# A change to a kernel

A Trainium2 kernel in Tile. Each change is traced through the code before it is run; then its result is given, and at the end why.

## The inputs

From the reference program:

~~~python
D_MODEL = 1024
BATCH = 1
SEQ = 256
DEPTH = 2
MIX_WIDTH = D_MODEL
GDN_HEADS = 4
GDN_HEAD_DIM = 128
GDN_WIDTH = GDN_HEADS * GDN_HEAD_DIM
GDN_CONV = 4
GDN_CHUNK = 64
NSA_HEADS = 8
NSA_KV_HEADS = 2
NSA_HEAD_DIM = 64
NSA_WIDTH = NSA_HEADS * NSA_HEAD_DIM
NSA_KV_WIDTH = NSA_KV_HEADS * NSA_HEAD_DIM
CMP_LEN = 32
CMP_STRIDE = 16
CMP_HIDDEN = 2 * NSA_HEAD_DIM
SEL_BLOCK = 64
N_SELECT = 16
WINDOW = 512
Q_BLOCK = 128
ROPE_THETA = 500000.0
ROT_DIM = NSA_HEAD_DIM // 4
D_FF = 2816
N_ADA = 9
NORM_EPS = 1e-6
IN_SIZES = (3 * GDN_WIDTH, GDN_WIDTH, GDN_HEADS, GDN_HEADS,
            NSA_WIDTH, NSA_KV_WIDTH, NSA_KV_WIDTH, NSA_KV_WIDTH,
            NSA_KV_WIDTH, NSA_KV_WIDTH, NSA_KV_WIDTH, 3 * NSA_HEADS)
IN_WIDTH = sum(IN_SIZES)
kernel_name = "hybrid_gdn_nsa_macaron_adaln"
~~~

The reference program's inputs, by name, type and shape:

~~~text
x: float32 [1, 256, 1024]
c: float32 [1, 1024]
positions: int32 [1, 256]
ada_w: float32 [2, 1024, 9216]
ada_b: float32 [2, 9216]
norm_g: float32 [2, 3, 1024]
ffn_w_in: float32 [2, 2, 1024, 5632]
ffn_w_out: float32 [2, 2, 2816, 1024]
mix_w_in: float32 [2, 1024, 3360]
gdn_conv_w: float32 [2, 4, 1536]
gdn_a_log: float32 [2, 4]
gdn_dt_bias: float32 [2, 4]
gdn_norm_g: float32 [2, 128]
cmp_pe_k: float32 [2, 32, 64]
cmp_w1_k: float32 [2, 2048, 128]
cmp_w2_k: float32 [2, 128, 64]
cmp_pe_v: float32 [2, 32, 64]
cmp_w1_v: float32 [2, 2048, 128]
cmp_w2_v: float32 [2, 128, 64]
nsa_norm_g: float32 [2, 64]
mix_w_out: float32 [2, 1024, 1024]
final_norm_g: float32 [1024]
~~~

## The kernel

This version passes the check below. Parts that the changes do not touch are left out, as marked.

~~~python
from contextlib import ExitStack
import concourse.bass as bass
import concourse.tile as tile
from concourse import mybir
from concourse._compat import with_exitstack
F32 = mybir.dt.float32
F32R = mybir.dt.float32r
BF16 = mybir.dt.bfloat16
I32 = mybir.dt.int32
U8 = mybir.dt.uint8
AF = mybir.ActivationFunctionType
OP = mybir.AluOpType
AX = mybir.AxisListType
PSUM = bass.MemoryType.PSUM
D = 1024
T = 256
DEPTH = 2
KT = 8
DFF = 2816
NF = 22
INW = 3360
GH = 4
NEG = -1.0e30
EPS = 1e-6
C_ID, C_U, C_W, C_Z, C_BO, C_INV, C_CM, C_LV, C_END = 0, 128, 256, 384, 640, 768, 776, 904, 1032
def const_arrays():
    import numpy as np
    p = np.arange(128)
    c = np.zeros((128, C_END), np.float32)
    c[:, C_ID:C_ID + 128] = np.eye(128)
    c[:, C_U:C_U + 128] = p[:, None] <= p[None, :]
    c[:, C_W:C_W + 128] = p[:, None] > p[None, :]
    c[:, C_Z + 127] = 1.0
    c[:64, C_BO] = 1.0
    c[64:, C_BO + 1] = 1.0
    c[:, C_INV:C_INV + 8] = np.power(np.float32(500000.0), -np.arange(8, dtype=np.float32) * np.float32(0.125))
    n = np.arange(32)
    for b in range(2):
        t = b * 128 + p
        ok = (n[None, :] < 15) & (16 * n[None, :] + 31 <= t[:, None])
        for g in range(2):
            o = C_CM + b * 64 + g * 32
            c[:, o:o + 32] = np.where(ok, 0.0, NEG)
    x = p[:, None] ^ p[None, :]
    lev = np.floor(np.log2(np.maximum(x, 1))) + 1
    c[:, C_LV:C_LV + 128] = lev * np.sign(p[:, None] - p[None, :])
    return c
@with_exitstack
def kernel_body(ctx: ExitStack, tc: tile.TileContext, A: dict, out: bass.AP, dbg=None):
    nc = tc.nc
    V, S, G, PE = nc.vector, nc.scalar, nc.gpsimd, nc.tensor
    dbg = dbg or {}
    cst = ctx.enter_context(tc.tile_pool(name="cst", bufs=1))
    wp = ctx.enter_context(tc.tile_pool(name="wp", bufs=1))
    work = ctx.enter_context(tc.tile_pool(name="work", bufs=1))
    hpool = work
    ps = ctx.enter_context(tc.tile_pool(name="ps", bufs=1, space=PSUM))
    def fr(ap):
        return ap.bitcast(F32)
    def dram(name, off, ap):
        a = A[name]
        return bass.AP(tensor=a.tensor, offset=a.offset + off, ap=ap)
    def acc():
        return ps.tile([128, 512], F32, tag="acc", name="acc", bufs=4)
    def sm():
        return ps.tile([128, 512], F32, tag="sm", name="sm", bufs=4)
    def show(name, ap):
        if name in dbg:
            nc.sync.dma_start(dbg[name], ap)
    CC = cst.tile([128, C_END], F32, name="CC")
    nc.sync.dma_start(CC, A["cst"])
    ident = CC[:, C_ID:C_ID + 128]
    U1 = CC[:, C_U:C_U + 128]
    W1 = CC[:, C_W:C_W + 128]
    BO = CC[:, C_BO:C_BO + 128]
    rt_ = work.tile([128, 4, 128], F32, tag="hh", name="rows")
    rows = [rt_[:, i] for i in range(4)]
    R0 = {"c": (0, 8), "g": (8, 48), "fin": (56, 8), "gdn": (64, 2), "nsa": (66, 4)}
    r0 = rows[0]
    nc.sync.dma_start(r0[0:8], dram("c", 0, [[128, 8], [1, 128]]))
    nc.sync.dma_start(r0[8:56], dram("norm_g", 0, [[128, 48], [1, 128]]))
    nc.sync.dma_start(r0[56:64], dram("final_norm_g", 0, [[128, 8], [1, 128]]))
    nc.sync.dma_start(r0[64:66], dram("gdn_norm_g", 0, [[128, 2], [1, 128]]))
    for g in range(2):
        nc.sync.dma_start(r0[66:68, g * 64:(g + 1) * 64], dram("nsa_norm_g", 0, [[64, 2], [1, 64]]))
    for l in range(DEPTH):
        nc.sync.dma_start(r0[68 + 16 * l:84 + 16 * l], dram("cmp_pe_k", l * 2048, [[128, 16], [1, 128]]))
        nc.sync.dma_start(rows[3][96 + 16 * l:112 + 16 * l], dram("cmp_pe_v", l * 2048, [[128, 16], [1, 128]]))
    for l in range(DEPTH):
        nc.sync.dma_start(rows[1 + l][0:72], dram("ada_b", l * 9 * D, [[128, 72], [1, 128]]))
    nc.sync.dma_start(rows[3][0:96], dram("gdn_conv_w", 0, [[128, 96], [1, 128]]))
    items = []
    def w_item(name, dma, subs):
        items.append(("w", name, dma, subs))
    def a_item(l, p):
        items.append(("a", (l, p), None, None))
    def full(raw, shape, pat):
        n = 1
        for s in shape:
            n *= s
        v = raw[:, :n]
        return v.rearrange(f"p ({pat}) -> p {pat}", **dict(zip(pat.split(), shape)))
    def ffn_in_items(l, i):
        for u in range(11):
            def dma(raw, u=u):
                r = full(raw, (8, 2, 256), "k s c")
                for s in range(2):
                    nc.sync.dma_start(r[:, :, s, :], dram("ffn_w_in", (l * 2 + i) * D * 2 * DFF + s * DFF + u * 256,
                                                [[2 * DFF, 128], [128 * 2 * DFF, 8], [1, 256]]))
            subs = [(lambda raw, j=j: full(raw, (8, 2, 256), "k s c")[:, :, :, j * 128:(j + 1) * 128], (8, 2, 128), "k s c")
                    for j in range(2)]
            w_item(("fi", l, i, u), dma, subs)
    def ffn_out_items(l, i):
        for u in range(4):
            for kh in range(2):
                def dma(raw, u=u, kh=kh):
                    r = full(raw, (11, 256), "k c")
                    nc.sync.dma_start(r, dram("ffn_w_out", (l * 2 + i) * DFF * D + kh * 11 * 128 * D + u * 256,
                                              [[D, 128], [128 * D, 11], [1, 256]]))
                subs = [(lambda raw, j=j: full(raw, (11, 256), "k c")[:, :, j * 128:(j + 1) * 128], (11, 128), "k c")
                        for j in range(2)]
                w_item(("fo", l, i, u, kh), dma, subs)
    def mix_in_items(l):
        def unit(tag, c0, n, by_k):
            def dma(raw):
                nc.sync.dma_start(full(raw, (8, n), "k c"), dram("mix_w_in", l * D * INW + c0,
                                                         [[INW, 128], [128 * INW, 8], [1, n]]))
            if by_k:
                subs = [(lambda raw, j=j: full(raw, (8, n), "k c")[:, 4 * j:4 * j + 4, :], (4, n), "k c") for j in range(2)]
            else:
                subs = [(lambda raw, j=j: full(raw, (8, n), "k c")[:, :, j * n // 2:(j + 1) * n // 2], (8, n // 2), "k c")
                        for j in range(2)]
            w_item((tag, l), dma, subs)
# ... lines 134 to 138 left out
        unit("z", 1536, 512, False)
        def dma(raw):
            r = full(raw, (2, 16, 128), "y k c")
            for y, nm in enumerate("kv"):
                nc.sync.dma_start(r[:, y], dram(f"cmp_w1_{nm}", l * 2048 * 128, [[128, 128], [128 * 128, 16], [1, 128]]))
        items.append(("c", ("cw", l), dma, None))
    def mix_out_items(l):
        for u in range(2):
            def dma(raw, u=u):
                r = full(raw, (8, 512), "k c")
                nc.sync.dma_start(r[:, 0:4], dram("mix_w_out", l * D * D + u * 512, [[D, 128], [128 * D, 4], [1, 512]]))
                for g in range(2):
                    nc.sync.dma_start(r[g * 64:(g + 1) * 64, 4:8],
                                      dram("mix_w_out", l * D * D + (512 + g * 256) * D + u * 512,
                                           [[D, 64], [64 * D, 4], [1, 512]]))
            subs = [(lambda raw, j=j: full(raw, (8, 512), "k c")[:, :, j * 256:(j + 1) * 256], (8, 256), "k c")
                    for j in range(2)]
            w_item(("mo", l, u), dma, subs)
    def build_items():
        nonlocal items
        order = []
        for l in range(DEPTH):
            for f in (lambda: ffn_in_items(l, 0), lambda: ffn_out_items(l, 0), lambda: mix_in_items(l),
                      lambda: mix_out_items(l), lambda: ffn_in_items(l, 1), lambda: ffn_out_items(l, 1)):
                f()
        ws, items = items, []
        for p in range(4):
            a_item(0, p)
        ada = [(0, p) for p in range(4, 18)] + [(1, p) for p in range(18)]
        at = {}
        for n, p in enumerate(ada[:8]):
            at.setdefault(1 + 2 * n, []).append(p)
        for n, p in enumerate(ada[8:14]):
            at.setdefault(18 + n, []).append(p)
        for n, p in enumerate(ada[14:20]):
            at.setdefault(25 + 3 * n, []).append(p)
        for n, p in enumerate(ada[20:]):
            at.setdefault(44 + 2 * n, []).append(p)
        for n, w in enumerate(ws):
            for p in at.pop(n, []):
                a_item(*p)
            items.append(w)
        assert not at
    build_items()
    RAWB, SPB = 3, 2
    st = {"dma": 0, "done": 0, "raw": {}, "made": [], "next": (0, 0), "deferred": []}
    def issue_dma():
        while st["dma"] < len(items) and st["dma"] < st["done"] + RAWB:
            kind, name, dma, _ = items[st["dma"]]
            raw = wp.tile([128, 4096], F32, tag="raw", name="raw", bufs=RAWB)
            if kind != "a":
                dma(raw)
            else:
                l, p = name
                nc.sync.dma_start(full(raw, (8, 512), "k c"), dram("ada_w", l * D * 9 * D + p * 512,
                                                           [[9 * D, 128], [128 * 9 * D, 8], [1, 512]]))
            st["raw"][st["dma"]] = raw
            st["dma"] += 1
    def produce():
        i, j = st["next"]
        issue_dma()
        kind, name, _, subs = items[i]
        if kind == "c":
            st["whole"] = (name, i, st["raw"][i])
            st["next"] = (i + 1, 0)
            return
        raw = st["raw"][i]
        if kind == "a":
            ada_piece(name, raw)
            j = 0
            n = 1
        else:
            view, shape, pat = subs[j]
            hi = wp.tile([128, 2048], F32R, tag="hi", name="hi", bufs=SPB)
            lo = wp.tile([128, 2048], F32R, tag="lo", name="lo", bufs=SPB)
            h, lw = full(hi, shape, pat), full(lo, shape, pat)
            src = view(raw)
            S.activation(h, src, AF.Copy)
            V.tensor_tensor(lw, src, fr(h), op=OP.subtract)
            st["made"].append(((name, j), h, lw))
            n = len(subs)
        if j + 1 < n:
            st["next"] = (i, j + 1)
        else:
            st["next"] = (i + 1, 0)
            del st["raw"][i]
            if "whole" not in st:
                st["done"] = i + 1
            issue_dma()
    def whole(name):
        while "whole" not in st:
            produce()
        assert st["whole"][0] == name
        return st["whole"][2]
    def whole_done():
        i = st.pop("whole")[1]
        st["done"] = st["next"][0]
        issue_dma()
    def more():
        i = st["next"][0]
        return i < len(items) and not ("whole" in st and i >= st["whole"][1] + RAWB)
    def take(name, j):
        while not st["made"]:
            produce()
        key, h, lw = st["made"].pop(0)
        assert key == (name, j), (key, name, j)
        while len(st["made"]) < SPB - 1 and more():
            produce()
        run_deferred()
        return h, lw
    def run_deferred():
        d, st["deferred"] = st["deferred"], []
        for n, f in d:
            if n <= 0:
                f()
            else:
                st["deferred"].append((n - 1, f))
    mod = [cst.tile([128, 72], F32, name=f"mod{l}") for l in range(DEPTH)]
    cond = cst.tile([128, 8], F32, name="cond")
    ncols = cst.tile([128, 100], F32, name="ncols")
    adab = [cst.tile([128, 72], F32, name=f"adab{l}") for l in range(DEPTH)]
    convw = cst.tile([128, 128], F32, name="convw")
    def small_vectors():
        p0 = sm()
        PE.transpose(p0[:, 0:100], r0[0:100, :], ident[0:100, 0:100])
        S.activation(cond, p0[:, 0:8], AF.Silu)
        V.tensor_copy(ncols, p0[:, 0:100])
        p1 = sm()
        for l in range(DEPTH):
            PE.transpose(p1[:, l * 128:l * 128 + 72], rows[1 + l][0:72, :], ident[0:72, 0:72])
        for l in range(DEPTH):
            V.tensor_copy(adab[l], p1[:, l * 128:l * 128 + 72])
        p2 = sm()
        PE.transpose(p2[:, 0:128], rows[3], ident)
        V.tensor_copy(convw, p2[:, 0:128])
    def norm_g(l, i):
        o = 8 + (l * 3 + i) * 8
        return ncols[:, o:o + 8]
    fin_g = ncols[:, 56:64]
    def ada_piece(lp, raw):
        l, p = lp
        r = full(raw, (8, 512), "k c")
        a = wp.tile([128, 512], F32, tag="ada", name="ada", bufs=2)
# ... lines 282 to 284 left out
        def fin():
            q = sm()
            for j in range(4):
                PE.matmul(q[:, 0:128], a[:, j * 128:(j + 1) * 128], CC[:, C_Z + 127 - j:C_Z + 255 - j],
                          start=(j == 0), stop=(j == 3))
            V.tensor_add(mod[l][:, 4 * p:4 * p + 4], q[:, 0:4], adab[l][:, 4 * p:4 * p + 4])
        st["deferred"].append((1, fin))
    xT = cst.tile([128, KT, T], F32, name="xT")
    ones = cst.tile([128, 128], F32, name="ones")
    V.memset(ones, 1.0)
    half = cst.tile([128, 8], F32, name="half")
    V.memset(half, -0.5)
    halfp = cst.tile([128, 8], F32, name="halfp")
    V.memset(halfp, 0.5)
    identb = cst.tile([128, 128], BF16, name="identb")
    mask_kq = cst.tile([128, 128], BF16, name="mask_kq")
    mask_qk = cst.tile([128, 128], BF16, name="mask_qk")
    cmask = cst.tile([128, 2, 64], BF16, name="cmask")
    LM = cst.tile([128, 2, 7, 128], U8, name="LM")
    def load_x():
        xr = work.tile([128, 2, D], F32, tag="hl", name="xr")
        for b in range(2):
            nc.sync.dma_start(xr[:, b], dram("x", b * 128 * D, [[D, 128], [1, D]]))
        for kk in range(4):
            q = acc()
            for k in range(2):
                for b in range(2):
                    PE.transpose(q[:, k * 256 + b * 128:k * 256 + (b + 1) * 128],
                                 xr[:, b, (2 * kk + k) * 128:(2 * kk + k + 1) * 128], ident)
            V.tensor_copy(xT[:, 2 * kk:2 * kk + 2], q.rearrange("p (k t) -> p k t", k=2))
    nst = {}
    def norm_begin():
        nst["S"] = work.tile([128, T], F32, tag="nS", name="nS")
    def norm_add(m):
        if m == 0:
            S.activation(nst["S"], xT[:, 0], AF.Square)
        else:
            sq = work.tile([128, T], F32, tag="nsq", name="nsq", bufs=2)
            S.activation(sq, xT[:, m], AF.Square)
            V.tensor_add(nst["S"], nst["S"], sq)
    def norm_cols():
        q = sm()
        for b in range(2):
            PE.matmul(q[:, b * 128:(b + 1) * 128], nst["S"][:, b * 128:(b + 1) * 128], ones, start=True, stop=True)
        v = work.tile([128, 2], F32, tag="nv", name="nv", bufs=2)
        V.tensor_scalar(v, q[:, 0:256:128], 1.0 / D, EPS, op0=OP.mult, op1=OP.add)
        r = work.tile([128, 2], F32, tag="nr", name="nr", bufs=2)
        G.tensor_tensor(r, v, half[:, 0:2], op=OP.pow)
        return r
    def norm_modulate(l, i):
        mc = mod[l][:, i * 24:(i + 1) * 24]
        am = work.tile([128, 8], F32, tag="am", name="am", bufs=2)
        V.scalar_tensor_tensor(am, mc[:, 8:16], 1.0, norm_g(l, i), op0=OP.add, op1=OP.mult)
        r = norm_cols()
        q = sm()
        for b in range(2):
            PE.matmul(q[:, b * 128:(b + 1) * 128], r[:, b:b + 1].to_broadcast([128, 128]), ident, start=True, stop=True)
        hh = work.tile([128, KT, T], F32R, tag="hh", name="hh")
        hl = work.tile([128, KT, T], F32R, tag="hl", name="hl")
        for k in range(KT):
            t = work.tile([128, T], F32, tag="nsq", name="nt", bufs=2)
            V.tensor_tensor(t, xT[:, k], q[:, 0:256], op=OP.mult)
            v = work.tile([128, T], F32, tag="nvv", name="nvv", bufs=2)
            V.tensor_scalar(v, t, am[:, k:k + 1], mc[:, k:k + 1], op0=OP.mult, op1=OP.add)
            S.activation(hh[:, k], v, AF.Copy)
            V.tensor_tensor(hl[:, k], v, fr(hh[:, k]), op=OP.subtract)
        return hh, hl
    def split_mm(o, wh, wl, xh, xl, first, last):
        PE.matmul(o, wh, xh, start=first, stop=False)
        PE.matmul(o, wh, xl, start=False, stop=False)
        PE.matmul(o, wl, xh, start=False, stop=last)
    def ffn(l, i):
        hh, hl = norm_modulate(l, 2 * i)
        with tc.tile_pool(name="ffp", bufs=1) as fp:
            ffn_body(l, i, hh, hl, fp)
    def ffn_body(l, i, hh, hl, work):
        n = 2 * i
        ah = work.tile([128, NF, T], F32R, tag="ah", name="ah")
        al = work.tile([128, NF, T], F32R, tag="al", name="al")
        for u in range(11):
            for j in range(2):
                wh, wl = take(("fi", l, i, u), j)
                q = acc()
                for s in range(2):
                    o = q[:, s * 256:(s + 1) * 256]
                    for k in range(KT):
                        split_mm(o, wh[:, k, s], wl[:, k, s], hh[:, k], hl[:, k], k == 0, k == KT - 1)
                f = 2 * u + j
                sg = work.tile([128, T], F32, tag="sg", name="sg", bufs=2)
                S.activation(sg, q[:, 0:256], AF.Silu)
                av = work.tile([128, T], F32, tag="av", name="av", bufs=2)
                V.tensor_tensor(av, sg, q[:, 256:512], op=OP.mult)
                S.activation(ah[:, f], av, AF.Copy)
                V.tensor_tensor(al[:, f], av, fr(ah[:, f]), op=OP.subtract)
        gate = work.tile([128, 8], F32, tag="gate", name="gate", bufs=2)
        V.tensor_scalar(gate, mod[l][:, n * 24 + 16:n * 24 + 24], 0.5, None, op0=OP.mult)
        norm_begin()
        for u in range(4):
            qs = [acc(), acc()]
            for kh in range(2):
                for j in range(2):
                    wh, wl = take(("fo", l, i, u, kh), j)
                    for k in range(11):
                        f = kh * 11 + k
                        split_mm(qs[j][:, 0:256], wh[:, k], wl[:, k], ah[:, f], al[:, f], f == 0, f == NF - 1)
            for j in range(2):
                m = 2 * u + j
                V.scalar_tensor_tensor(xT[:, m], qs[j][:, 0:256], gate[:, m:m + 1], xT[:, m], op0=OP.mult, op1=OP.add)
                norm_add(m)
    CS = cst.tile([128, 2, 16], F32, name="CS")
    SN = cst.tile([128, 2, 16], F32, name="SN")
    gl = cst.tile([128, DEPTH, 2, 4], F32, name="gl")
    def mix_consts():
        for s in range(7):
            for a in range(2):
                V.tensor_scalar(LM[:, a, s], CC[:, C_LV:C_LV + 128], float((s + 1) * (1 - 2 * a)), None, op0=OP.is_equal)
        for l in range(DEPTH):
            nc.sync.dma_start(gl[:, l, 0], dram("gdn_a_log", l * 4, [[0, 128], [1, 4]]))
            nc.sync.dma_start(gl[:, l, 1], dram("gdn_dt_bias", l * 4, [[0, 128], [1, 4]]))
        pi = cst.tile([128, 2], I32, name="pi")
        nc.sync.dma_start(pi, dram("positions", 0, [[1, 128], [128, 2]]))
        V.tensor_copy(identb, ident)
        V.tensor_scalar(mask_kq, W1, NEG, None, op0=OP.mult)
        up = cst.tile([128, 128], F32, name="up")
        V.tensor_sub(up, U1, ident)
        V.tensor_scalar(mask_qk, up, NEG, None, op0=OP.mult)
        V.tensor_copy(cmask, CC[:, C_CM:C_CM + 128].rearrange("p (b c) -> p b c", b=2))
        pf = cst.tile([128, 2], F32, name="pf")
        V.tensor_copy(pf, pi)
        ang = cst.tile([128, 2, 16], F32, name="ang")
        inv = CC[:, C_INV:C_INV + 8]
        for b in range(2):
            V.tensor_scalar(ang[:, b, 0:8], inv, pf[:, b:b + 1], None, op0=OP.mult)
            V.tensor_copy(ang[:, b, 8:16], ang[:, b, 0:8])
        n = cst.tile([128, 2, 16], F32, name="angn")
        big = 12582912.0
        V.tensor_scalar(n, ang, 0.15915494309189535, None, op0=OP.mult)
        V.tensor_scalar(n[:, :, 8:16], n[:, :, 8:16], 0.25, None, op0=OP.add)
        V.tensor_scalar(n, n, big, None, op0=OP.add)
        V.tensor_scalar(n, n, big, None, op0=OP.subtract)
        import numpy as np
        c1 = 6.28125
        c2 = float(np.float32(int((2 * np.pi - c1) * 2 ** 18) / 2 ** 18))
        c3 = float(np.float32(2 * np.pi - c1 - c2))
        for c in (c1, c2, c3):
            V.scalar_tensor_tensor(ang, n, -c, ang, op0=OP.mult, op1=OP.add)
        V.tensor_scalar(ang[:, :, 8:16], ang[:, :, 8:16], float(np.float32(np.pi / 2)), None, op0=OP.add)
        lim = 3.1415925
        V.tensor_scalar(ang, ang, lim, -lim, op0=OP.min, op1=OP.max)
        sc = cst.tile([128, 2, 16], F32, name="sc")
        S.activation(sc, ang, AF.Sin)
        for b in range(2):
            for h in range(2):
                V.tensor_copy(CS[:, b, 8 * h:8 * h + 8], sc[:, b, 8:16])
            V.tensor_scalar(SN[:, b, 0:8], sc[:, b, 0:8], -1.0, None, op0=OP.mult)
            V.tensor_copy(SN[:, b, 8:16], sc[:, b, 0:8])
    def token_mix(l):
        hh, hl = norm_modulate(l, 1)
        with tc.tile_pool(name="mxp", bufs=1) as mp:
            y = mix_body(l, hh, hl, mp)
        mix_out(l, *y)
    def mix_body(l, hh, hl, work):
        outer = hpool
        M = {}
        w2 = work.tile([128, 2, 64], F32, tag="w2", name="w2")
        for nm in "kv":
            nc.sync.dma_start(w2[:, "kv".index(nm)], dram(f"cmp_w2_{nm}", l * 128 * 64, [[64, 128], [1, 64]]))
        ba = work.tile([128, 2, 8], F32, tag="ba", name="ba")
        qn = work.tile([128, 2, 4, 2, 64], F32, tag="qn", name="qn")
        kn = work.tile([128, 2, 4, 2, 64], F32, tag="kn", name="kn")
        vp = work.tile([128, 2, 2, 2, 128], F32, tag="vp", name="vp")
        gr = work.tile([128, 2, 8, 3], F32, tag="gr", name="gr")
        G.memset(vp, 0.0)
        qkv = work.tile([128, 12, T], F32, tag="qkv", name="qkv")
        sz = work.tile([128, 4, T], F32, tag="sz", name="sz")
        def ytiles():
            if "y" not in M:
                M["y"] = (outer.tile([128, KT, T], F32R, tag="hh", name="yh"), outer.tile([128, KT, T], F32R, tag="hl", name="yl"))
            return M["y"]
        def nat(tag, n):
            qs = [acc(), acc()]
            for j in range(2):
                wh, wl = take((tag, l), j)
                for b in range(2):
                    t = slice(b * 128, (b + 1) * 128)
                    for k in range(4):
                        split_mm_nat(qs[b][:, :n], hh[:, 4 * j + k, t], hl[:, 4 * j + k, t], wh[:, k], wl[:, k],
                                     j == 0 and k == 0, j == 1 and k == 3)
            return qs
        def split_mm_nat(o, xh, xl, wh, wl, first, last):
            PE.matmul(o, xh, wh, start=first, stop=False)
            PE.matmul(o, xh, wl, start=False, stop=False)
            PE.matmul(o, xl, wh, start=False, stop=last)
        def proj_t(tag, j):
            wh, wl = take((tag, l), j)
            q = acc()
            for c in range(2):
                o = q[:, c * 256:(c + 1) * 256]
                for k in range(KT):
                    cs = slice(c * 128, (c + 1) * 128)
                    split_mm(o, wh[:, k, cs], wl[:, k, cs], hh[:, k], hl[:, k], k == 0, k == KT - 1)
            return q
        def main():
# ... lines 488 to 494 left out
            for u in range(3):
                for j in range(2):
                    q = proj_t(f"qkv{u}", j)
                    for c in range(2):
                        m = 4 * u + 2 * j + c
                        cx = work.tile([128, T + 3], F32, tag="cx", name="cx", bufs=2)
# ... lines 501 to 530 left out
        beta = work.tile([128, 2, 4], F32, tag="beta", name="beta")
        gg = work.tile([128, 2, 4], F32, tag="gg", name="gg")
        def small(name):
            return work.tile([128, 2, 4], F32, tag="s_" + name, name=name)
        def beta_g():
# ... lines 536 to 539 left out
            nea = work.tile([128, 4], F32, tag="s_nea", name="nea")
# ... lines 541 to 560 left out
            V.scalar_tensor_tensor(gg, p, -1.0, nea[:, None, :].to_broadcast([128, 2, 4]), op0=OP.mult, op1=OP.mult)
        def bc(ap, n):
            return ap[:, :, None].to_broadcast([ap.shape[0], ap.shape[1], n])
        def gdn():
# ... lines 565 to 567 left out
            def sums(src, o):
                sq = work.tile([128, 4, T], F32, tag="gm", name="sq")
                S.activation(sq, src, AF.Square)
                for b in range(2):
                    q = sm()
                    for h in range(4):
                        PE.matmul(q[:, h * 128:(h + 1) * 128], sq[:, h, b * 128:(b + 1) * 128], ones, start=True, stop=True)
                    V.tensor_scalar(o[:, b], q[:, 0:512:128], EPS, None, op0=OP.add)
# ... lines 576 to 587 left out
            gm = work.tile([128, 2, 4, 128], F32, tag="gm", name="gm")
            for b in range(2):
                V.tensor_tensor(gm[:, b], U1[:, None, :].to_broadcast([128, 4, 128]), bc(gg[:, b], 128), op=OP.mult)
            dec = work.tile([128, 4, 3, 128], F32, tag="dec", name="dec")
# ... lines 592 to 602 left out
            NT = work.tile([128, 2, 4, 128], F32, tag="NT", name="NT")
            MT = work.tile([128, 4, 128], F32, tag="MT", name="MT")
            AT = dec.rearrange("p h c t -> p h (c t)")
# ... lines 606 to 616 left out
            vs = work.tile([128, 2, 4, 128], F32, tag="vs", name="vs")
# ... lines 618 to 623 left out
            TVP = work.tile([128, 3, 2, 4, 128], F32, tag="qkv", name="TVP")
            Tt, Vt, Pt = TVP[:, 0], TVP[:, 1], TVP[:, 2]
            def lm(a, s):
                return LM[:, a, s][:, None, :].to_broadcast([128, 4, 128])
# ... lines 628 to 657 left out
            uu = work.tile([128, 2, 4, 128], F32, tag="NT", name="uu")
# ... lines 659 to 675 left out
            osq = work.tile([128, 4, T], F32, tag="gm", name="osq")
# ... lines 677 to 710 left out
        def nsa():
            while not M.get("nat"):
                yield "wait"
            ge = work.tile([128, 2, 8, 3], F32, tag="ge", name="ge")
# ... lines 715 to 717 left out
            t1 = work.tile([128, 2, 8, 16], F32, tag="rt1", name="rt1")
            t2 = work.tile([128, 2, 8, 16], F32, tag="rt2", name="rt2")
            def rope(x, nh, b):
                c = CS[:, b][:, None, :].to_broadcast([128, nh, 16])
                s1 = SN[:, b, 0:8][:, None, :].to_broadcast([128, nh, 8])
                s2 = SN[:, b, 8:16][:, None, :].to_broadcast([128, nh, 8])
                a, d = t1[:, b, 0:nh], t2[:, b, 0:nh]
                V.tensor_tensor(a, x[:, :, 0:16], c, op=OP.mult)
                V.tensor_tensor(d[:, :, 0:8], x[:, :, 8:16], s1, op=OP.mult)
                V.tensor_tensor(d[:, :, 8:16], x[:, :, 0:8], s2, op=OP.mult)
                V.tensor_tensor(x[:, :, 0:16], a, d, op=OP.add)
# ... lines 729 to 733 left out
            qT = work.tile([128, 4, T], F32, tag="qT", name="qT")
# ... lines 735 to 741 left out
            KB = work.tile([128, 2, 2, T], F32, tag="KB", name="KB")
# ... lines 743 to 753 left out
            for kind, pe in ((0, r_pe_k(l)), (1, r_pe_v(l))):
# ... lines 755 to 757 left out
                a = work.tile([128, 2, 128], F32, tag="cA", name="cA")
# ... lines 759 to 761 left out
                blk = work.tile([128, 16, 2, 32], F32, tag="blk", name="blk")
# ... lines 763 to 771 left out
                hd = work.tile([64, 128], F32, tag="hid", name="hid")
# ... lines 773 to 775 left out
                hid[kind] = work.tile([128, 64], F32, tag=f"hT{kind}", name="hT")
# ... lines 777 to 779 left out
            KC = work.tile([128, 64], F32, tag="KC", name="KC")
            G.memset(KC, 0.0)
            VC = work.tile([64, 128], F32, tag="VC", name="VC")
# ... lines 783 to 793 left out
            ptT = work.tile([128, 2, 512], F32, tag="blk", name="ptT")
# ... lines 795 to 798 left out
            for b in range(2):
# ... lines 800 to 804 left out
                mx = work.tile([128, 8], F32, tag="cmx", name="cmx")
# ... lines 806 to 808 left out
                pc = work.tile([128, 8, 32], F32, tag="pc", name="pc")
                V.tensor_tensor(pc, qv, bc(mx, 32), op=OP.subtract)
                S.activation(pc, pc, AF.Exp, scale=scale)
                sc_ = work.tile([128, 8], F32, tag="csm", name="csm")
# ... lines 813 to 822 left out
                pct = work.tile([64, 512], F32, tag="pct", name="pct")
                S.activation(pct, q[0:64], AF.Copy)
                O = ps.tile([128, 512], F32, tag="sm", name="O", bufs=4)
                PE.matmul(O, VC, pct, start=True, stop=False, skip_group_check=True)
                yield
                for r in range(4):
                    banks = [[(0, 0), (1, 0)]] if b == 0 else [[(0, 0), (0, 1)], [(1, 0), (1, 1)]]
                    for bi, parts in enumerate(banks):
                        q = acc()
                        p = work.tile([128, 512], F32, tag="p", name="p", bufs=2)
# ... lines 833 to 842 left out
                        mx = work.tile([128, 4], F32, tag="mx", name="mx", bufs=2)
                        V.tensor_reduce(mx[:, 0:ng], q.rearrange("p (x k) -> p x k", x=ng), axis=AX.X, op=OP.max)
                        V.tensor_scalar(mx[:, 0:ng], mx[:, 0:ng], -scale, None, op0=OP.mult)
                        su = work.tile([128, 4], F32, tag="su", name="su", bufs=2)
# ... lines 847 to 873 left out
                oo = work.tile([128, 2, 512], F32, tag="qn", name="oo")
# ... lines 875 to 880 left out
                st_ = work.tile([128, 4, 2], F32, tag="nst", name="nst")
                V.tensor_scalar(st_, q.rearrange("p (r c) -> p r c", r=4)[:, :, 0:2], 1.0 / 64, EPS, op0=OP.mult, op1=OP.add)
                rs = work.tile([128, 8], F32, tag="nrs", name="nrs")
                G.tensor_tensor(rs, st_.rearrange("p r g -> p (r g)"), half, op=OP.pow)
                yield
                rb = work.tile([128, 4, 2, 64], F32, tag="kn", name="nrb")
# ... lines 887 to 904 left out
    def mix_out(l, yh, yl):
        norm_begin()
        for u in range(2):
            for j in range(2):
                wh, wl = take(("mo", l, u), j)
                q = acc()
                for c in range(2):
                    m = 4 * u + 2 * j + c
                    o = q[:, c * 256:(c + 1) * 256]
                    cs = slice(c * 128, (c + 1) * 128)
                    for k in range(KT):
                        split_mm(o, wh[:, k, cs], wl[:, k, cs], yh[:, k], yl[:, k], k == 0, k == KT - 1)
                    V.scalar_tensor_tensor(xT[:, m], o, mod[l][:, 24 + 16 + m:24 + 17 + m], xT[:, m], op0=OP.mult, op1=OP.add)
                    norm_add(m)
    def r_pe_k(l):
        return ncols[:, 68 + 16 * l:84 + 16 * l]
    def r_pe_v(l):
        return convw[:, 96 + 16 * l:112 + 16 * l]
    issue_dma()
    small_vectors()
    load_x()
    norm_begin()
    for m in range(KT):
        norm_add(m)
    mix_consts()
    while not st["made"] and st["next"][0] < 4:
# ... lines 931 to 933 left out
    for l in range(DEPTH):
# ... lines 935 to 940 left out
    r = norm_cols()
    for kk in range(4):
        xg = work.tile([128, 2, T], F32, tag="xg", name="xg", bufs=2)
        for k in range(2):
            V.tensor_scalar(xg[:, k], xT[:, 2 * kk + k], fin_g[:, 2 * kk + k:2 * kk + k + 1], None, op0=OP.mult)
        q = acc()
        for b in range(2):
            for k in range(2):
                PE.transpose(q[:, b * 256 + k * 128:b * 256 + (k + 1) * 128], xg[:, k, b * 128:(b + 1) * 128], ident)
        for b in range(2):
            o = work.tile([128, 256], F32, tag="of", name="of", bufs=4)
            S.activation(o, q[:, b * 256:(b + 1) * 256], AF.Copy, scale=r[:, b:b + 1])
            nc.sync.dma_start(bass.AP(tensor=out.tensor, offset=out.offset + b * 128 * D + kk * 256, ap=[[D, 128], [1, 256]]), o)
_INS = ['x', 'c', 'positions', 'ada_w', 'ada_b', 'norm_g', 'ffn_w_in', 'ffn_w_out', 'mix_w_in',
        'gdn_conv_w', 'gdn_a_log', 'gdn_dt_bias', 'gdn_norm_g', 'cmp_pe_k', 'cmp_w1_k', 'cmp_w2_k',
        'cmp_pe_v', 'cmp_w1_v', 'cmp_w2_v', 'nsa_norm_g', 'mix_w_out', 'final_norm_g']
def kernel(**inputs):
# ... lines 958 to 966 left out
    for name, a in host.items():
        arrays[f"in_{name}_dram"] = a
        args[name] = nc.dram_tensor(f"in_{name}_dram", a.shape, _mybir.dt.from_np(a.dtype), kind="ExternalInput").ap()
    o = nc.dram_tensor("out_0_dram", (1, T, D), _mybir.dt.from_np(_np.dtype("float32")), kind="ExternalOutput").ap()
# ... lines 971 to 975 left out
~~~

## The check

Each version is built for the chip and then run in the instruction-level simulator with its race detector on. The run must end, and the outputs must be finite and agree with the reference within bounds. A version can fail by a data race, a semaphore race, a deadlock, NaN or inf, wrong values, a read of memory that it has not written, or a refusal by the build. The simulator fills memory that was never written with NaN and refuses most reads of bytes that still belong to an earlier tile. Tile gives a tile its slot at its first write; tiles of one tag take their slots in the order in which the code first writes them, while other ready work may be reordered; a deadlock over slots is found when the kernel is built.

## Change 1, to the kernel above

~~~diff
--- before.py
+++ after.py
@@ -22,7 +22,7 @@
 GH = 4
 NEG = -1.0e30
 EPS = 1e-6
-C_ID, C_U, C_W, C_Z, C_BO, C_INV, C_CM, C_LV, C_END = 0, 128, 256, 384, 640, 768, 776, 904, 1032
+C_ID, C_U, C_W, C_SEL, C_BO, C_INV, C_CM, C_LV, C_END = 0, 128, 256, 384, 416, 544, 552, 680, 808
 def const_arrays():
     import numpy as np
     p = np.arange(128)
@@ -30,7 +30,7 @@
     c[:, C_ID:C_ID + 128] = np.eye(128)
     c[:, C_U:C_U + 128] = p[:, None] <= p[None, :]
     c[:, C_W:C_W + 128] = p[:, None] > p[None, :]
-    c[:, C_Z + 127] = 1.0
+    c[:, C_SEL:C_SEL + 32] = p[:, None] % 32 == np.arange(32)[None, :]
     c[:64, C_BO] = 1.0
     c[64:, C_BO + 1] = 1.0
     c[:, C_INV:C_INV + 8] = np.power(np.float32(500000.0), -np.arange(8, dtype=np.float32) * np.float32(0.125))
@@ -68,27 +68,28 @@
         if name in dbg:
             nc.sync.dma_start(dbg[name], ap)
     CC = cst.tile([128, C_END], F32, name="CC")
-    nc.sync.dma_start(CC, A["cst"])
+    S.dma_start(CC, A["cst"])
     ident = CC[:, C_ID:C_ID + 128]
     U1 = CC[:, C_U:C_U + 128]
     W1 = CC[:, C_W:C_W + 128]
+    sel = CC[:, C_SEL:C_SEL + 32]
     BO = CC[:, C_BO:C_BO + 128]
     rt_ = work.tile([128, 4, 128], F32, tag="hh", name="rows")
     rows = [rt_[:, i] for i in range(4)]
     R0 = {"c": (0, 8), "g": (8, 48), "fin": (56, 8), "gdn": (64, 2), "nsa": (66, 4)}
     r0 = rows[0]
-    nc.sync.dma_start(r0[0:8], dram("c", 0, [[128, 8], [1, 128]]))
-    nc.sync.dma_start(r0[8:56], dram("norm_g", 0, [[128, 48], [1, 128]]))
-    nc.sync.dma_start(r0[56:64], dram("final_norm_g", 0, [[128, 8], [1, 128]]))
-    nc.sync.dma_start(r0[64:66], dram("gdn_norm_g", 0, [[128, 2], [1, 128]]))
+    S.dma_start(r0[0:8], dram("c", 0, [[128, 8], [1, 128]]))
+    S.dma_start(r0[8:56], dram("norm_g", 0, [[128, 48], [1, 128]]))
+    S.dma_start(r0[56:64], dram("final_norm_g", 0, [[128, 8], [1, 128]]))
+    S.dma_start(r0[64:66], dram("gdn_norm_g", 0, [[128, 2], [1, 128]]))
     for g in range(2):
-        nc.sync.dma_start(r0[66:68, g * 64:(g + 1) * 64], dram("nsa_norm_g", 0, [[64, 2], [1, 64]]))
+        S.dma_start(r0[66:68, g * 64:(g + 1) * 64], dram("nsa_norm_g", 0, [[64, 2], [1, 64]]))
     for l in range(DEPTH):
-        nc.sync.dma_start(r0[68 + 16 * l:84 + 16 * l], dram("cmp_pe_k", l * 2048, [[128, 16], [1, 128]]))
-        nc.sync.dma_start(rows[3][96 + 16 * l:112 + 16 * l], dram("cmp_pe_v", l * 2048, [[128, 16], [1, 128]]))
+        S.dma_start(r0[68 + 16 * l:84 + 16 * l], dram("cmp_pe_k", l * 2048, [[128, 16], [1, 128]]))
+        S.dma_start(rows[3][96 + 16 * l:112 + 16 * l], dram("cmp_pe_v", l * 2048, [[128, 16], [1, 128]]))
     for l in range(DEPTH):
-        nc.sync.dma_start(rows[1 + l][0:72], dram("ada_b", l * 9 * D, [[128, 72], [1, 128]]))
-    nc.sync.dma_start(rows[3][0:96], dram("gdn_conv_w", 0, [[128, 96], [1, 128]]))
+        S.dma_start(rows[1 + l][0:72], dram("ada_b", l * 9 * D, [[128, 72], [1, 128]]))
+    S.dma_start(rows[3][0:96], dram("gdn_conv_w", 0, [[128, 96], [1, 128]]))
     items = []
     def w_item(name, dma, subs):
         items.append(("w", name, dma, subs))
@@ -162,8 +163,10 @@
                       lambda: mix_out_items(l), lambda: ffn_in_items(l, 1), lambda: ffn_out_items(l, 1)):
                 f()
         ws, items = items, []
-        for p in range(4):
+        for p in (2, 3, 0):
             a_item(0, p)
+        items.append(ws.pop(0))
+        a_item(0, 1)
         ada = [(0, p) for p in range(4, 18)] + [(1, p) for p in range(18)]
         at = {}
         for n, p in enumerate(ada[:8]):
@@ -174,13 +177,13 @@
             at.setdefault(25 + 3 * n, []).append(p)
         for n, p in enumerate(ada[20:]):
             at.setdefault(44 + 2 * n, []).append(p)
-        for n, w in enumerate(ws):
+        for n, w in enumerate(ws, 1):
             for p in at.pop(n, []):
                 a_item(*p)
             items.append(w)
         assert not at
     build_items()
-    RAWB, SPB = 3, 2
+    RAWB, SPB, PRI = 3, 2, 600
     st = {"dma": 0, "done": 0, "raw": {}, "made": [], "next": (0, 0), "deferred": []}
     def issue_dma():
         while st["dma"] < len(items) and st["dma"] < st["done"] + RAWB:
@@ -190,8 +193,10 @@
                 dma(raw)
             else:
                 l, p = name
-                nc.sync.dma_start(full(raw, (8, 512), "k c"), dram("ada_w", l * D * 9 * D + p * 512,
-                                                           [[9 * D, 128], [128 * 9 * D, 8], [1, 512]]))
+                for h in range(2):
+                    nc.sync.dma_start(full(raw, (8, 512), "k c")[:, 4 * h:4 * h + 4],
+                                      dram("ada_w", l * D * 9 * D + h * 4 * 128 * 9 * D + p * 512,
+                                           [[9 * D, 128], [128 * 9 * D, 4], [1, 512]]))
             st["raw"][st["dma"]] = raw
             st["dma"] += 1
     def produce():
@@ -282,13 +287,19 @@
         V.tensor_scalar(a, r[:, 0], cond[:, 0:1], None, op0=OP.mult)
         for k in range(1, 8):
             V.scalar_tensor_tensor(a, r[:, k], cond[:, k:k + 1], a, op0=OP.mult, op1=OP.add)
-        def fin():
-            q = sm()
-            for j in range(4):
-                PE.matmul(q[:, 0:128], a[:, j * 128:(j + 1) * 128], CC[:, C_Z + 127 - j:C_Z + 255 - j],
-                          start=(j == 0), stop=(j == 3))
-            V.tensor_add(mod[l][:, 4 * p:4 * p + 4], q[:, 0:4], adab[l][:, 4 * p:4 * p + 4])
-        st["deferred"].append((1, fin))
+        tr = wp.tile([128, 512], F32, tag="adt", name="adt")
+        V.transpose(tr, a)
+        if p % 2 == 0:
+            st["ar"] = wp.tile([128, 2, 16], F32, tag="adr", name="adr", bufs=2)
+        V.tensor_reduce(st["ar"][:, p % 2], tr.rearrange("p (c i) -> p c i", i=32), axis=AX.X, op=OP.add)
+        if p % 2 == 1:
+            ar = st["ar"]
+            def fin():
+                q = sm()
+                for j in range(4):
+                    PE.matmul(q[32 * j:32 * j + 32, 0:8], sel, ar.rearrange("p a c -> p (a c)")[:, j::4], start=True, stop=True)
+                V.tensor_add(mod[l][:, 4 * p - 4:4 * p + 4], q[:, 0:8], adab[l][:, 4 * p - 4:4 * p + 4])
+            st["deferred"].append((1, fin))
     xT = cst.tile([128, KT, T], F32, name="xT")
     ones = cst.tile([128, 128], F32, name="ones")
     V.memset(ones, 1.0)
@@ -313,72 +324,103 @@
                                  xr[:, b, (2 * kk + k) * 128:(2 * kk + k + 1) * 128], ident)
             V.tensor_copy(xT[:, 2 * kk:2 * kk + 2], q.rearrange("p (k t) -> p k t", k=2))
     nst = {}
-    def norm_begin():
+    def norm_begin(l, i):
         nst["S"] = work.tile([128, T], F32, tag="nS", name="nS")
-    def norm_add(m):
+        nst["xa"] = work.tile([128, KT, T], F32, tag="xa", name="xa")
+        if l < DEPTH:
+            nst["am"] = work.tile([128, 8], F32, tag="am", name="am", bufs=2)
+            V.scalar_tensor_tensor(nst["am"], mod[l][:, i * 24 + 8:i * 24 + 16], 1.0, norm_g(l, i), op0=OP.add, op1=OP.mult)
+        else:
+            nst["am"] = fin_g
+    def norm_add(m, last=False):
         if m == 0:
             S.activation(nst["S"], xT[:, 0], AF.Square)
         else:
             sq = work.tile([128, T], F32, tag="nsq", name="nsq", bufs=2)
             S.activation(sq, xT[:, m], AF.Square)
-            V.tensor_add(nst["S"], nst["S"], sq)
+            if last:
+                nst["sq"] = sq
+            else:
+                V.tensor_add(nst["S"], nst["S"], sq)
+        S.activation(nst["xa"][:, m], xT[:, m], AF.Copy, scale=nst["am"][:, m:m + 1])
     def norm_cols():
         q = sm()
         for b in range(2):
-            PE.matmul(q[:, b * 128:(b + 1) * 128], nst["S"][:, b * 128:(b + 1) * 128], ones, start=True, stop=True)
+            o = q[:, b * 128:(b + 1) * 128]
+            PE.matmul(o, nst["S"][:, b * 128:(b + 1) * 128], ones, start=True, stop=False)
+            PE.matmul(o, nst["sq"][:, b * 128:(b + 1) * 128], ones, start=False, stop=True)
         v = work.tile([128, 2], F32, tag="nv", name="nv", bufs=2)
         V.tensor_scalar(v, q[:, 0:256:128], 1.0 / D, EPS, op0=OP.mult, op1=OP.add)
         r = work.tile([128, 2], F32, tag="nr", name="nr", bufs=2)
         G.tensor_tensor(r, v, half[:, 0:2], op=OP.pow)
         return r
     def norm_modulate(l, i):
-        mc = mod[l][:, i * 24:(i + 1) * 24]
-        am = work.tile([128, 8], F32, tag="am", name="am", bufs=2)
-        V.scalar_tensor_tensor(am, mc[:, 8:16], 1.0, norm_g(l, i), op0=OP.add, op1=OP.mult)
-        r = norm_cols()
-        q = sm()
-        for b in range(2):
-            PE.matmul(q[:, b * 128:(b + 1) * 128], r[:, b:b + 1].to_broadcast([128, 128]), ident, start=True, stop=True)
-        hh = work.tile([128, KT, T], F32R, tag="hh", name="hh")
-        hl = work.tile([128, KT, T], F32R, tag="hl", name="hl")
-        for k in range(KT):
-            t = work.tile([128, T], F32, tag="nsq", name="nt", bufs=2)
-            V.tensor_tensor(t, xT[:, k], q[:, 0:256], op=OP.mult)
-            v = work.tile([128, T], F32, tag="nvv", name="nvv", bufs=2)
-            V.tensor_scalar(v, t, am[:, k:k + 1], mc[:, k:k + 1], op0=OP.mult, op1=OP.add)
-            S.activation(hh[:, k], v, AF.Copy)
-            V.tensor_tensor(hl[:, k], v, fr(hh[:, k]), op=OP.subtract)
+        with tc.high_priority(offset=PRI):
+            sh = mod[l][:, i * 24:i * 24 + 8]
+            r = norm_cols()
+            q = sm()
+            for b in range(2):
+                PE.matmul(q[:, b * 128:(b + 1) * 128], r[:, b:b + 1].to_broadcast([128, 128]), ident, start=True, stop=True)
+            hh = work.tile([128, KT, T], F32R, tag="hh", name="hh")
+            hl = work.tile([128, KT, T], F32R, tag="hl", name="hl")
+            xa = nst["xa"]
+            for k in range(KT):
+                t = work.tile([128, T], F32, tag="nsq", name="nt", bufs=2)
+                V.tensor_tensor(t, xa[:, k], q[:, 0:256], op=OP.mult)
+                S.activation(hh[:, k], t, AF.Identity, bias=sh[:, k:k + 1])
+                V.scalar_tensor_tensor(hl[:, k], t, sh[:, k:k + 1], fr(hh[:, k]), op0=OP.add, op1=OP.subtract)
         return hh, hl
     def split_mm(o, wh, wl, xh, xl, first, last):
         PE.matmul(o, wh, xh, start=first, stop=False)
         PE.matmul(o, wh, xl, start=False, stop=False)
         PE.matmul(o, wl, xh, start=False, stop=last)
+    def fast_mm(o, wh, wl, xh, xl, first, last):
+        PE.matmul(o, wh, xh, start=first, stop=False, skip_group_check=True)
+        PE.matmul(o, wl, xh, start=False, stop=False, skip_group_check=True)
+        PE.matmul(o, wh, xl, start=False, stop=last, skip_group_check=True)
+    def ffn_act(work, f, q, ah, al):
+        sg = work.tile([128, T], F32, tag="sg", name="sg", bufs=2)
+        S.activation(sg, q[:, 0:256], AF.Silu)
+        av = work.tile([128, T], F32, tag="av", name="av", bufs=2)
+        V.tensor_tensor(av, sg, q[:, 256:512], op=OP.mult)
+        S.activation(ah[:, f], av, AF.Copy)
+        V.tensor_tensor(al[:, f], av, fr(ah[:, f]), op=OP.subtract)
     def ffn(l, i):
         hh, hl = norm_modulate(l, 2 * i)
         with tc.tile_pool(name="ffp", bufs=1) as fp:
             ffn_body(l, i, hh, hl, fp)
     def ffn_body(l, i, hh, hl, work):
         n = 2 * i
+        nxt = (l, 1) if i == 0 else (l + 1, 0)
         ah = work.tile([128, NF, T], F32R, tag="ah", name="ah")
         al = work.tile([128, NF, T], F32R, tag="al", name="al")
-        for u in range(11):
-            for j in range(2):
-                wh, wl = take(("fi", l, i, u), j)
+        subs = [(u, j) for u in range(11) for j in range(2)]
+        first = []
+        for u, j in subs:
+                w = take(("fi", l, i, u), j)
                 q = acc()
+                f = 2 * u + j
+                if f < 2:
+                    first.append((q, w))
+                    if f == 0:
+                        continue
+                    for k in range(KT):
+                        for qq, (wh, wl) in first:
+                            for s in range(2):
+                                fast_mm(qq[:, s * 256:(s + 1) * 256], wh[:, k, s], wl[:, k, s], hh[:, k], hl[:, k],
+                                        k == 0 and s == 0, k == KT - 1 and s == 1)
+                    for ff in range(2):
+                        ffn_act(work, ff, first[ff][0], ah, al)
+                    continue
+                wh, wl = w
                 for s in range(2):
                     o = q[:, s * 256:(s + 1) * 256]
                     for k in range(KT):
                         split_mm(o, wh[:, k, s], wl[:, k, s], hh[:, k], hl[:, k], k == 0, k == KT - 1)
-                f = 2 * u + j
-                sg = work.tile([128, T], F32, tag="sg", name="sg", bufs=2)
-                S.activation(sg, q[:, 0:256], AF.Silu)
-                av = work.tile([128, T], F32, tag="av", name="av", bufs=2)
-                V.tensor_tensor(av, sg, q[:, 256:512], op=OP.mult)
-                S.activation(ah[:, f], av, AF.Copy)
-                V.tensor_tensor(al[:, f], av, fr(ah[:, f]), op=OP.subtract)
+                ffn_act(work, f, q, ah, al)
         gate = work.tile([128, 8], F32, tag="gate", name="gate", bufs=2)
         V.tensor_scalar(gate, mod[l][:, n * 24 + 16:n * 24 + 24], 0.5, None, op0=OP.mult)
-        norm_begin()
+        norm_begin(*nxt)
         for u in range(4):
             qs = [acc(), acc()]
             for kh in range(2):
@@ -387,10 +429,11 @@
                     for k in range(11):
                         f = kh * 11 + k
                         split_mm(qs[j][:, 0:256], wh[:, k], wl[:, k], ah[:, f], al[:, f], f == 0, f == NF - 1)
-            for j in range(2):
-                m = 2 * u + j
-                V.scalar_tensor_tensor(xT[:, m], qs[j][:, 0:256], gate[:, m:m + 1], xT[:, m], op0=OP.mult, op1=OP.add)
-                norm_add(m)
+            with tc.high_priority(offset=PRI):
+                for j in range(2):
+                    m = 2 * u + j
+                    V.scalar_tensor_tensor(xT[:, m], qs[j][:, 0:256], gate[:, m:m + 1], xT[:, m], op0=OP.mult, op1=OP.add)
+                    norm_add(m, m == KT - 1)
     CS = cst.tile([128, 2, 16], F32, name="CS")
     SN = cst.tile([128, 2, 16], F32, name="SN")
     gl = cst.tile([128, DEPTH, 2, 4], F32, name="gl")
@@ -399,10 +442,10 @@
             for a in range(2):
                 V.tensor_scalar(LM[:, a, s], CC[:, C_LV:C_LV + 128], float((s + 1) * (1 - 2 * a)), None, op0=OP.is_equal)
         for l in range(DEPTH):
-            nc.sync.dma_start(gl[:, l, 0], dram("gdn_a_log", l * 4, [[0, 128], [1, 4]]))
-            nc.sync.dma_start(gl[:, l, 1], dram("gdn_dt_bias", l * 4, [[0, 128], [1, 4]]))
+            S.dma_start(gl[:, l, 0], dram("gdn_a_log", l * 4, [[0, 128], [1, 4]]))
+            S.dma_start(gl[:, l, 1], dram("gdn_dt_bias", l * 4, [[0, 128], [1, 4]]))
         pi = cst.tile([128, 2], I32, name="pi")
-        nc.sync.dma_start(pi, dram("positions", 0, [[1, 128], [128, 2]]))
+        S.dma_start(pi, dram("positions", 0, [[1, 128], [128, 2]]))
         V.tensor_copy(identb, ident)
         V.tensor_scalar(mask_kq, W1, NEG, None, op0=OP.mult)
         up = cst.tile([128, 128], F32, name="up")
@@ -465,9 +508,9 @@
             qs = [acc(), acc()]
             for j in range(2):
                 wh, wl = take((tag, l), j)
-                for b in range(2):
-                    t = slice(b * 128, (b + 1) * 128)
-                    for k in range(4):
+                for k in range(4):
+                    for b in range(2):
+                        t = slice(b * 128, (b + 1) * 128)
                         split_mm_nat(qs[b][:, :n], hh[:, 4 * j + k, t], hl[:, 4 * j + k, t], wh[:, k], wl[:, k],
                                      j == 0 and k == 0, j == 1 and k == 3)
             return qs
@@ -903,7 +946,7 @@
                     gens.remove(g)
         return M["y"]
     def mix_out(l, yh, yl):
-        norm_begin()
+        norm_begin(l, 2)
         for u in range(2):
             for j in range(2):
                 wh, wl = take(("mo", l, u), j)
@@ -914,23 +957,23 @@
                     cs = slice(c * 128, (c + 1) * 128)
                     for k in range(KT):
                         split_mm(o, wh[:, k, cs], wl[:, k, cs], yh[:, k], yl[:, k], k == 0, k == KT - 1)
-                    V.scalar_tensor_tensor(xT[:, m], o, mod[l][:, 24 + 16 + m:24 + 17 + m], xT[:, m], op0=OP.mult, op1=OP.add)
-                    norm_add(m)
+                    with tc.high_priority(offset=PRI):
+                        V.scalar_tensor_tensor(xT[:, m], o, mod[l][:, 24 + 16 + m:24 + 17 + m], xT[:, m], op0=OP.mult, op1=OP.add)
+                        norm_add(m, m == KT - 1)
     def r_pe_k(l):
         return ncols[:, 68 + 16 * l:84 + 16 * l]
     def r_pe_v(l):
         return convw[:, 96 + 16 * l:112 + 16 * l]
-    issue_dma()
     small_vectors()
     load_x()
-    norm_begin()
-    for m in range(KT):
-        norm_add(m)
-    mix_consts()
-    while not st["made"] and st["next"][0] < 4:
+    while st["next"][0] < 5:
         produce()
     while st["deferred"]:
         run_deferred()
+    norm_begin(0, 0)
+    for m in range(KT):
+        norm_add(m, m == KT - 1)
+    mix_consts()
     for l in range(DEPTH):
         ffn(l, 0)
         show(f"x{l}0", xT)
@@ -938,19 +981,19 @@
         show(f"x{l}1", xT)
         ffn(l, 1)
         show(f"x{l}2", xT)
-    r = norm_cols()
     for kk in range(4):
-        xg = work.tile([128, 2, T], F32, tag="xg", name="xg", bufs=2)
-        for k in range(2):
-            V.tensor_scalar(xg[:, k], xT[:, 2 * kk + k], fin_g[:, 2 * kk + k:2 * kk + k + 1], None, op0=OP.mult)
         q = acc()
         for b in range(2):
             for k in range(2):
-                PE.transpose(q[:, b * 256 + k * 128:b * 256 + (k + 1) * 128], xg[:, k, b * 128:(b + 1) * 128], ident)
-        for b in range(2):
-            o = work.tile([128, 256], F32, tag="of", name="of", bufs=4)
-            S.activation(o, q[:, b * 256:(b + 1) * 256], AF.Copy, scale=r[:, b:b + 1])
-            nc.sync.dma_start(bass.AP(tensor=out.tensor, offset=out.offset + b * 128 * D + kk * 256, ap=[[D, 128], [1, 256]]), o)
+                PE.transpose(q[:, b * 256 + k * 128:b * 256 + (k + 1) * 128],
+                             nst["xa"][:, 2 * kk + k, b * 128:(b + 1) * 128], ident)
+        nst[kk] = q
+    r = norm_cols()
+    for b in range(2):
+        o = work.tile([128, D], F32, tag="hh" if b else "hl", name="of")
+        for kk in range(4):
+            S.activation(o[:, kk * 256:(kk + 1) * 256], nst[kk][:, b * 256:(b + 1) * 256], AF.Copy, scale=r[:, b:b + 1])
+        nc.sync.dma_start(bass.AP(tensor=out.tensor, offset=out.offset + b * 128 * D, ap=[[D, 128], [1, D]]), o)
 _INS = ['x', 'c', 'positions', 'ada_w', 'ada_b', 'norm_g', 'ffn_w_in', 'ffn_w_out', 'mix_w_in',
         'gdn_conv_w', 'gdn_a_log', 'gdn_dt_bias', 'gdn_norm_g', 'cmp_pe_k', 'cmp_w1_k', 'cmp_w2_k',
         'cmp_pe_v', 'cmp_w1_v', 'cmp_w2_v', 'nsa_norm_g', 'mix_w_out', 'final_norm_g']
~~~

### Trace

1. The diff, in order.
- Constants: `C_Z` goes, `C_SEL` (32 columns) comes, and `CC` shrinks from 1032 to 808 columns.
- Startup loads move from the sync queue to the scalar queue.
- `build_items`: the head becomes a(0,2), a(0,3), a(0,0), w0, a(0,1), with the rest numbered from 1.
- `issue_dma`: each ada load is split into two halves.
- `ada_piece`: uses `V.transpose`, `tensor_reduce` into `adr`, and one `fin` per pair writing 8 columns of `mod[l]`.
- `norm_begin(l, i)`: now allocates `xa` and computes `am` from `mod`. `norm_add` fills `xa` and holds back the last square.
- `norm_modulate`: reads `xa`, with the shift as bias.
- `ffn_body`: the first two subunits are interleaved by `fast_mm`, and `norm_begin(*nxt)` stands before the output loop.
- `nat` has its loops swapped, `mix_out` calls `norm_begin(l, 2)`, and the startup order and final output change.

2. Constants. C_SEL=384, plus 32 gives 416=C_BO; 416+128=544; 544+8=552; 552+128=680; 680+128=808. `C_Z` was read only in the old `fin`, which is removed. These agree.

3. Space in bytes per partition. Added: `xa` 8192, `adt` 2048, `adr` 2×128=256. Removed: `nvv` 2048, `xg` 4096, `of` 4096, `CC` 896. The net is −640, so there is no growth.

4. Does the new column reduction give the right sums? With 32×32 blocks, `tr[32P+i, 32c+j] = a[32P+j, 32c+i]`. The reduction gives `ar[32P+i, c]`, the sum over j. `sel` as stationary sums over P, so output row 32j+m takes `c = j, j+4, ...`, which is column 128q+32j+m. For p odd the eight outputs are columns 4p−4 to 4p+3, as `mod` expects. The four `start=True` matmuls write partitions 0, 32, 64 and 96 onward, one quadrant each; the Trainium skill's PSUM page says a first matmul clears only the bank × quadrants it writes. All 128 rows of `q[:, 0:8]` are written before the add.

5. Pairing. p=2 makes `ar`, p=3 fills its second half; p=0 makes another, w0 intervenes without touching `st["ar"]`, and p=1 fills it. Later pairs run in order (4,5), (6,7), and so on. The startup loop runs to `next=(5,0)`, leaving `made` holding w0 subs 0 and 1; both deferred `fin`s are then drained. `norm_begin(0, 0)` reads `mod[0][:, 8:16]`, written by the p=3 `fin`. `norm_modulate(0, 0)` reads columns 0:8, written by the p=1 `fin`. Both are ready.

6. Interleaved first two subunits. `take(...,1)` produces a third `hi`/`lo` while the first two are still unread, with `SPB=2`. Could that lock? The third tile's first write waits for the matmuls on the first tile; those need `hh`, `hl` and two already made weights, not the third. Ready PE work can go ahead, so no cycle appears. In `fast_mm`, `start` is set only at k=0, s=0; the s=1 columns find their bits clear in that same bank and overwrite, then accumulate. The two `qq` are separate banks. Closed.

7. `nat`: `qs[0]` and `qs[1]` are different banks, and each gets its start at j=0, k=0 and its stop at j=1, k=3. Swapping b and k leaves each sum alone.

8. `norm_begin(*nxt)` now reads `mod` earlier than the old `norm_modulate` did. For the first `ffn(0, 0)`, `nxt=(0, 1)`, and it executes
`V.scalar_tensor_tensor(nst["am"], mod[l][:, i * 24 + 8:i * 24 + 16], ...)`, which is `mod[0][:, 32:40]`. Those columns belong to p=8 (32:36) and p=9 (36:40), and only that pair's `fin` writes them, as 4·9−4=32 to 40. Is that `fin` issued first?

9. Placement. `ada[0]=(0,4)`, so `ada[5]=(0,9)`, with key 1+2·5=11. Because `enumerate(ws, 1)` follows the pop, the numbering keeps w0..w10 as the eleven `fi` units and w11 as `("fo",0,0,0,0)`. Thus a(0,9) stands between w10 and w11; a(0,8) stands before w9.

10. The takes by hand. Startup leaves two made entries. `take(fi 0, 0)` pops one and leaves one, so nothing is produced. `take(fi 0, 1)` pops the second, leaving zero below `SPB - 1`=1, so it produces a(0,4) and w1 sub 0. From there each take pops one entry and produces the next. A middle trip, `take(fi 5, 0)`, pops w5 sub 0 and makes w5 sub 1. The last, `take(fi 10, 1)`, pops w10 sub 1, then produces a(0,9), which appends `(1, fin)` to `deferred`, then w11 sub 0. It ends with one `run_deferred()`: n=1 is not `<= 0`, so the entry goes back as `(0, fin)`. The `fin` has not been issued.

11. After that take come the matmuls, `ffn_act`, `gate` and `norm_begin(0, 1)`. `gate` reads columns 16:24, which are p=4 and 5, with their `fin` long issued. The next `take` is `("fo",0,0,0,0), 0`, inside the loop after `norm_begin`; there the `fin` for 8 and 9 finally runs. So in code order the read of `mod[0][:, 32:40]` precedes its only writer. Tracking by program order makes the later add wait behind the read, not the reverse. Does anything else fill those bytes? `mod` is a `cst` tile with no memset, and earlier `fin`s cover 0:32 only. The printed hunk context supplies the hidden `ada_piece` lines' work on `a`, which does not write `mod`.

12. Consequence. The bytes hold the NaN fill. `am=(NaN+1)*norm_g` is NaN; `norm_add(0)` scales `xa` by it, so `xa`, `hh` and everything in `token_mix(0)` are NaN. The old kernel read these columns in `norm_modulate(0, 1)`, after the eight `fo` units had run the `fin`.

13. Remaining places. The final `norm_begin` has l=2=DEPTH and uses `fin_g`, with no `mod` index. Four `acc` tiles held as `nst[kk]` match `bufs=4`. The held-back square is read by `norm_cols` before the `nt` tiles need its slot. The lines left out of `gdn`, `beta_g`, `main`, `kernel` and `mix_in_items` do not bear on step 11.

14. Weighing. The early read in `norm_begin(0, 1)` is fixed by code order and occurs on every schedule; nothing before it failed. The cause is unwritten bytes, and the visible form under NaN filling should be NaN in `am`. A report naming the unwritten read itself is the second possibility. The forecast is failure by NaN.

Verdict before the run: it produces NaN or inf (chance of passing: 4 in 100).

### Result

The version read memory that it had not written, or went out of bounds.

~~~text
RuntimeError: Attempt to read data for sbuf tensor mod0_83 (id: 8) accessed memory that's uninitialized
~~~

## Trying a fix

Steps 8 to 11 found this fault: `mod0_83` in the message is evidently `mod[0]`, read at columns 32:40 by `norm_begin(0, 1)`. The repair must issue the read after the `fin` of p=9; placing it after the first `fo` unit's takes leaves the load schedule intact.

~~~diff
--- before.py
+++ after.py
@@ -421,5 +421,4 @@
         gate = work.tile([128, 8], F32, tag="gate", name="gate", bufs=2)
         V.tensor_scalar(gate, mod[l][:, n * 24 + 16:n * 24 + 24], 0.5, None, op0=OP.mult)
-        norm_begin(*nxt)
         for u in range(4):
             qs = [acc(), acc()]
@@ -430,4 +429,6 @@
                         f = kh * 11 + k
                         split_mm(qs[j][:, 0:256], wh[:, k], wl[:, k], ah[:, f], al[:, f], f == 0, f == NF - 1)
+            if u == 0:
+                norm_begin(*nxt)
             with tc.high_priority(offset=PRI):
                 for j in range(2):
~~~

With u=0 the first `fo` take issues the waiting `fin`, so the add into `mod[0][:, 32:40]` precedes the read in code order and Tile makes the read wait. `norm_begin` still precedes the first `norm_add`. No tile is added. Layer 1's columns 32:40 come from keys 48 and 50, likely early enough, as are those for `mix_out`. A wrong value hidden behind the first error, perhaps in `fast_mm`, remains the main risk. Chance of passing: 86 in 100.

The patched version passed the check.

The pass confirms that the moved `norm_begin(*nxt)` was the reader. The patch cures the fault: the read now follows its writer in code order, so Tile makes it wait; it was not run on a chip. It gives up only that call's place before the u=0 takes. By the count of step 10, key 10 instead of 11 for piece 9 in `build_items` would also mend it (not run): `take(fi 10, 0)` would then issue the `fin`. The other hunks passed together; no run tested one alone.

## Why change 1 failed

Outside loops and without a manual dependency, of the writers of its bytes a reader waits only for those that stand before it in code order; here a deferred `fin` placed after it cannot supply its bytes. A chip would be harmed (not run): the scale would come from whatever those bytes held, since the add is written after the read. The starting kernel was protected because `norm_modulate(0, 1)` read these columns after the eight `fo` units.

The trace in hindsight. The cause was right, but the form forecast was not: the result is a refused read of unwritten bytes, where the forecast was NaN. Steps 8 to 11 decided it, and their recounts hold.

Step 12 is false in its second sentence, that `am` "is NaN" and that `xa` and `hh` "are NaN"; its first, "The bytes hold the NaN fill", agrees with the check as printed. The simulator stopped at the read, so no such values were reached.

Step 14 repeats it: "the visible form under NaN filling should be NaN in `am`". The true form is the unwritten read, which the step ranked as "the second possibility".

The first message named no columns; after the patch the check showed no second fault.

To carry over. When a change moves a read of a lazily produced vector earlier, or its deferred writer later, count which take issues the deferred writer of those columns, and check that it comes before the read in code order.
